# A change to a kernel

A Trainium2 kernel in raw Bass. Each change is traced through the code before it is run; then its result is given, and at the end why.

## The inputs

From the reference program:

~~~python
D_MODEL = 1024
BATCH = 1
SEQ = 256
DEPTH = 2
EPS = 1e-6
GLA_HEADS = 4
GLA_DK = 128
GLA_DV = 256
GLA_GATE_RANK = 16
GLA_GATE_TAU = 16.0
GLA_CHUNK = 64
GLA_PROJ = GLA_HEADS * (2 * GLA_DK + 2 * GLA_DV) + GLA_GATE_RANK
SWA_HEADS = 16
SWA_KV_HEADS = 4
SWA_GROUP = SWA_HEADS // SWA_KV_HEADS
SWA_HEAD_DIM = 64
SWA_WINDOW = 128
SWA_BLOCK = 128
ROT_DIM = SWA_HEAD_DIM // 4
ROPE_THETA = 500000.0
PEER_HEADS = 8
PEER_N_KEYS = 128
PEER_EXPERTS = PEER_N_KEYS * PEER_N_KEYS
PEER_TOPK = 16
PEER_QDIM = 256
PEER_BLOCK = 128
CHUNK = 64
Q_BLOCK = 128
D_FF = 4 * D_MODEL
A_HEADS = 4
A_DQK = 128
A_DV = D_MODEL // A_HEADS
B_HEADS = 8
B_NOPE = 128
B_ROPE = 64
B_VDIM = D_MODEL // B_HEADS
B_QLORA = 384
B_KVLORA = 256
ROPE_THETA_2 = 10000.0
N_A = DEPTH // 2
N_B = DEPTH - N_A
A_PROJ = A_HEADS * (2 * A_DQK + A_DV) + D_MODEL + 2 * A_HEADS
_drawn_inputs = setup_inputs
def setup_inputs(seed=0):
    out = dict(first_inputs(seed))
    for name, value in second_inputs(seed + 1).items():
        if name != "x":
            out[name + "_2"] = value
    return out
def setup_inputs(seed=0):
    import zlib
    import numpy as np
    out = dict(_drawn_inputs(seed))
    spreads = {}
    factors = {'norm_g': 3.314,
     'gla_b_g2': 4.359,
     'gla_norm_g': 7.062,
     'kv_mod_b': 6.407,
     'kv_norm_g': 8.0,
     'swa_sinks': 8.0,
     'mod_b_2': 2.682,
     'norm_g_2': 3.094,
     'a_head_norm_2': 8.0,
     'b_q_norm_2': 8.0,
     'kv_mod_b_2': 8.0,
     'kv_norm_2': 8.0,
     'kv_lora_norm_2': 8.0}
    for name, (base, spread) in spreads.items():
        noise = np.random.default_rng([zlib.crc32(name.encode()), seed]).standard_normal(out[name].shape)
        drawn = base * np.exp(spread * noise) if base else spread * noise
        out[name] = __import__('jax').numpy.asarray(drawn.astype(out[name].dtype))
    for name, factor in factors.items():
        out[name] = (out[name] * factor).astype(out[name].dtype)
    return out
~~~

## The kernel

This version passes the check below. Parts that the changes do not touch are left out, as marked.

~~~python
from contextlib import ExitStack
import numpy as np
import concourse.bass as bass
from concourse import mybir
from concourse.alu_op_type import AluOpType as ALU
ACT = mybir.ActivationFunctionType
AX = mybir.AxisListType.X
F32 = mybir.dt.float32
I32 = mybir.dt.int32
U32 = mybir.dt.uint32
F32R = mybir.dt.float32r
P = 128
D = 1024
DC = D // P
SEQ = 256
NT = SEQ // P
EPS = 1e-6
SLAB = 2048
RING = 2
BANK = 512
NEG = -1.0e30
H_GLA, DV = 4, 256
GATE_TAU = 16.0
CHUNK = 64
SWA_H, SWA_KV, SWA_D = 16, 4, 64
PEER_H, KEYS, TOPK = 8, 128, 16
N_EXP = KEYS * KEYS
HK = PEER_H * TOPK
LORA_Q, LORA_KV, NOPE, ROPE, MLA_H = 384, 256, 128, 64, 8
# ... lines 30 to 38 left out
START = {}
# ... lines 40 to 42 left out
    START[_name] = N_SLABS
# ... lines 44 to 49 left out
TILES = 128
TILE0 = {}
# ... lines 52 to 54 left out
        TILE0[_name] = _at
        _at += 2 * _n
STRIPS = 28
FIRST_STRIPS = 6
LOOP_STRIPS = 11
MOD1 = [0, 6]
KVMOD1 = 12
MOD2 = [14, 20]
KVMOD2 = 26
SH1, SC1, G1, SH2, SC2, G2 = range(6)
COLS = {}
N_COLS = 0
for _name, _n in [("c", 8), ("c2", 8), ("mod_b", STRIPS * 8), ("norm1", 32), ("kvn1", 8), ("fin", 8),
                  ("norm2", 64), ("kvn2", 8), ("b_g2", 4), ("qn", 3), ("kvl", 2), ("pos", 4)]:
    COLS[_name] = N_COLS
# ... lines 70 to 82 left out
def build(nc, io, marks):
    new_marks = {}
    with ExitStack() as ctx:
        def sb(name, shape, dt=F32):
            return ctx.enter_context(nc.sbuf_tensor(name, shape, dt))
        def sem(name):
            return ctx.enter_context(nc.semaphore(name))
# ... lines 90 to 93 left out
        gate = sb("gate", [P, KEYS * SEQ])
        ring = sb("ring", [P, RING, SLAB])
        small = sb("small", [P, 4224])
        cols = sb("cols", [P, N_COLS])
# ... lines 98 to 100 left out
        modc = sb("modc", [P, STRIPS, 8])
# ... lines 102 to 107 left out
        iota = sb("iota", [P, P])
        band = sb("band", [P, 2 * P])
        after = sb("after", [P, 2 * P])
# ... lines 111 to 114 left out
        ps = ctx.enter_context(nc.psum_tensor("ps", [P, 8, BANK], F32))
        pos_i = sb("pos_i", [P, 4], I32)
        q_i = sb("q_i", [P, NT * 40], I32)
        split_hi = sb("split_hi", [P, 2, D], F32R)
        split_lo = sb("split_lo", [P, 2, D], F32R)
# ... lines 120 to 123 left out
            hT_lo = scope.enter_context(nc.sbuf_tensor("hT_lo", [P, DC, SEQ], F32R))
            hT_hi = scope.enter_context(nc.sbuf_tensor("hT_hi", [P, DC, SEQ], F32R))
        mod_w = sb("mod_w", [P, 2, D])
        mod_acc = sb("mod_acc", [P, D])[:, :]
        gate_hi = sb("gate_hi", [P, 2, SEQ], F32R)
        gate_lo = sb("gate_lo", [P, 2, SEQ], F32R)
# ... lines 130 to 143 left out
        def bc(ap, *shape):
            return ap.to_broadcast([P, *shape])
        common = Area(gate)
# ... lines 147 to 150 left out
        LAYER = common.at
        vector_steps, scalar_steps, tensor_steps, gpsimd_steps = (
            sem("vector_steps"), sem("scalar_steps"), sem("tensor_steps"), sem("gpsimd_steps"))
# ... lines 154 to 160 stand in the diff
        sems = {"V": vector_steps, "A": scalar_steps, "T": tensor_steps, "G": gpsimd_steps, "S": slab_used, "L": lo_free}
        inputs_landed = sem("inputs_landed")
        gla_in_landed = sem("gla_inputs_landed")
        head_norm_landed = sem("head_norm_landed")
        first_mod_landed = [[sem(f"first_mod_landed_{q}{k}") for k in range(DC)] for q in ("scalar", "gpsimd")]
        first_mod_used = sem("first_mod_used")
        mod_landed = [sem("mod_landed0"), sem("mod_landed1")]
        mod_used = sem("mod_used")
        strip_added = sem("strip_added")
        strip_summed = sem("strip_summed")
        strip_stored = sem("strip_stored")
        u_drained = sem("u_drained")
        hot_rows, hot_cols = sem("hot_rows"), sem("hot_cols")
        hot_equal = sem("hot_equal")
        mlp_drained, mlp_squared, hid_made = sem("mlp_drained"), sem("mlp_squared"), sem("hid_made")
        routes_full = sem("routes_full")
        out_written = sem("out_written")
# ... lines 178 to 180 left out
            def step(self, mark=None):
                self.n += 1
                if mark:
                    new_marks[mark] = (self.key, self.n)
                return 1
            def wait_ge(self, semaphore, value):
                if self.seen.get(id(semaphore), 0) < value:
                    self.seen[id(semaphore)] = value
                    self.eng.wait_ge(semaphore, value)
        def when(mark):
            key, value = marks.get(mark, ("V", 1))
            return sems[key], value
# ... lines 193 to 196 left out
        def ps_reg(bank, col, n):
            return ps[:, bank, col:col + n]
# ... lines 199 to 220 left out
        mod_slots = [mod_w[:, k, :] for k in range(2)]
# ... lines 222 to 243 left out
        def first_mod_store(v, strips, bank):
            v.wait_ge(*when(f"first_strip{strips[1]}.sum"))
# ... lines 246 to 249 left out
        def strip_sum_tensor(acc, bank, at=0):
            for j in range(8):
                last = nc.tensor.matmul(ps[:, bank, at + j:at + j + 1], acc[:, j * P:(j + 1) * P], ones[:, 0:1],
                                        start=True, stop=True)
            return last
        def first_mod_tensor(t, strips, bank):
            for mark in free[bank]:
                t.wait_ge(*when(mark))
            for n, s in enumerate(strips):
                t.eng.wait_ge(first_mod_used, (s + 1) * DC)
# ... lines 260 to 287 stand in the diff
                v.wait_ge(vector_steps, v.n)
                nc.vector.tensor_tensor(diag, ident[:, :].unsqueeze(1).to_broadcast([P, 8, P]),
                                        source.unsqueeze(2).to_broadcast([P, 8, P]), ALU.mult) \
# ... lines 291 to 311 left out
        def stats_scalar(a, name, after, src=None, n=D, parts=NT):
# ... lines 313 to 359 left out
        def turned_vector(v, name, dst, mul=None, add=None, bank=0, chunks=DC, out=None):
# ... lines 361 to 372 left out
        def slab(t, s):
            for e in range(2):
                t.eng.wait_ge(slab_landed[s % RING][e], 16 * (s // RING + 1))
            return ring[:, s % RING, :]
        def gemm_T(t, name, weights, blocks, chunks, src, ready, bank=0, nbanks=4):
            per = min(blocks, 4 if chunks == 3 else SLAB // (chunks * P))
            for b in range(blocks):
# ... lines 380 to 385 left out
                for c in range(chunks):
                    for mark in ready(c):
                        t.wait_ge(*when(mark))
                    at = (b % per) * chunks * P + c * P
# ... lines 390 to 397 left out
        def gemm_M(t, name, weights, chunks, per, width, src, ready, bank=0):
# ... lines 399 to 403 left out
            for c in range(chunks):
# ... lines 405 to 408 left out
                for nb in range(nbs):
                    n = min(BANK, width - nb * BANK)
                    at = (c % per) * width + nb * BANK
# ... lines 412 to 422 left out
        def residual_vector(v, name, ready, bank=0, scale=None, returned=0):
            for i in range(NT):
                for nb in range(2):
                    b = bank + 2 * nb + i
                    cut = slice(nb * BANK, (nb + 1) * BANK)
# ... lines 428 to 599 left out
        def gla_scalar(a):
            for g in range(4):
                a.wait_ge(*when(f"gla_qk.full{g}"))
                dst = (q if g < 2 else k)[:, 2 * (g % 2):2 * (g % 2) + 2, :].rearrange("p a b -> p (a b)")
# ... lines 604 to 643 left out
        def gla_vector(v):
# ... lines 645 to 697 left out
            for n in range(NCH - 1):
                bk = 4 + 2 * (n % 2)
                v.wait_ge(*when(f"gla.kv{n}"))
                for h in range(H_GLA):
# ... lines 702 to 704 left out
                    else:
                        at = (n + 1) * CHUNK - 1
# ... lines 707 to 717 left out
            for i in range(NT):
                v.wait_ge(*when(f"gla.oc{i}0"))
                v.wait_ge(*when(f"gla.oc{i}1"))
                for h in range(H_GLA):
                    cut = slice(h * DV, (h + 1) * DV)
# ... lines 723 to 734 left out
        A = Area(small)
        e_sel = A.take(3, NT, HK)
        top_v = A.take(2 * PEER_H, TOPK)
        top_if = A.take(2 * PEER_H, TOPK)
# ... lines 739 to 743 left out
        c_pf = A.take(HK)
        match = A.take(4, TOPK, TOPK)
        s_left = cand2[:, 0:KEYS]
        assert A.at <= 4224
        B = Area(small)
        selT = B.take(3, SEQ)
        hot_c = [B.take(8, KEYS) for _ in range(2)]
        hot_r = [B.take(8, KEYS // 2) for _ in range(2)]
        assert B.at <= 4224
        def split_gemm_T(t, name, weights, blocks, hi, lo, nbanks=4):
# ... lines 754 to 776 left out
        def peer_score_tensor(t, l):
            split_gemm_T(t, f"pq{l}", f"peer_q{l}", 2 * PEER_H, hT_hi, hT_lo)
            for i in range(NT):
                for g in range(2 * PEER_H):
# ... lines 781 to 785 left out
                    ins = nc.tensor.matmul(ps[:, bk, (g % 4) * KEYS:(g % 4 + 1) * KEYS], peer_qT[:, g, i * P:(i + 1) * P],
# ... lines 787 to 789 left out
                        free[bk] = [f"sc{l}.out{i}{g // 4}"]
            for b in range(4):
                for mark in free[b]:
# ... lines 793 to 838 stand in the diff
                    for e in range(2):
# ... lines 840 to 859 stand in the diff
            a.wait_ge(x_kept, 16 * (l + 1))
            for c in range(DC):
                a.wait_ge(*when(f"n2_{l}.T{c}"))
                nc.scalar.activation(hT_hi[:, c, :], hT[:, c, :], ACT.Copy) \
                    .then_inc(scalar_steps, a.step(f"pq{l}.hi{c}"))
            for g in range(8):
                for e in range(2):
                    if g < 7:
                        split_hi_scalar(a, f"peer_q{l}", 0, g + 1, e)
                a.wait_ge(*when(f"pq{l}.full{g}"))
                nc.scalar.activation(peer_qT[:, 2 * g:2 * g + 2, :].rearrange("p a b -> p (a b)"),
                                     ps[:, g % 4, :], ACT.Copy).then_inc(scalar_steps, a.step(f"pq{l}.out{g}"))
            for i in range(NT):
                for g in range(4):
                    a.wait_ge(*when(f"sc{l}.full{i}{g}"))
                    nc.scalar.activation(scores[:, i, 4 * g:4 * g + 4, :].rearrange("p a b -> p (a b)"),
                                         ps[:, 4 + g, :], ACT.Copy).then_inc(scalar_steps, a.step(f"sc{l}.out{i}{g}"))
# ... lines 877 to 904 stand in the diff
            v.wait_ge(vector_steps, v.n)
            nc.vector.max_index(idx[:, 0:8], vals[:, 0:8], src).then_inc(vector_steps, v.step())
            nc.vector.match_replace(left, vals[:, 0:8], src, -3.0e38).then_inc(vector_steps, v.step())
# ... lines 908 to 911 left out
        def peer_choose_vector(v, l):
# ... lines 913 to 916 left out
            for i in range(NT):
# ... lines 918 to 922 left out
                nc.vector.tensor_copy(top_if, top_i).then_inc(vector_steps, v.step())
                for h in range(PEER_H):
# ... lines 925 to 931 left out
                    top16(v, cand, cand2, e_sel[:, 2, i, h * TOPK:(h + 1) * TOPK], c_i[:, h * TOPK:(h + 1) * TOPK])
                v.wait_ge(vector_steps, v.n)
                for part, (op, n) in enumerate(((ALU.logical_shift_right, 4), (ALU.bitwise_and, 15))):
                    nc.vector.tensor_scalar(c_part, c_i, n, None, op).then_inc(vector_steps, v.step())
                    v.wait_ge(vector_steps, v.n)
                    nc.vector.tensor_copy(c_pf, c_part).then_inc(vector_steps, v.step())
# ... lines 938 to 957 stand in the diff
                        v.wait_ge(vector_steps, v.n)
            w = e_sel[:, 2, :, :].rearrange("p t (h k) -> p (t h) k", k=TOPK)
            big = stat[:, 0:NT * PEER_H]
            nc.vector.tensor_copy(big.unsqueeze(2), w[:, :, 0:1]).then_inc(vector_steps, v.step())
            v.wait_ge(vector_steps, v.n)
            nc.vector.tensor_tensor(w, w, big.unsqueeze(2).to_broadcast([P, NT * PEER_H, TOPK]), ALU.subtract) \
                .then_inc(vector_steps, v.step(f"chosen{l}"))
            v.wait_ge(*when(f"weights{l}.exp"))
            nc.vector.tensor_reduce(big, w, AX, ALU.add).then_inc(vector_steps, v.step())
# ... lines 967 to 969 left out
            nc.vector.tensor_tensor(w, w, stat[:, 16:32].unsqueeze(2).to_broadcast([P, NT * PEER_H, TOPK]), ALU.mult) \
                .then_inc(vector_steps, v.step(f"weights{l}"))
            for i in range(NT):
# ... lines 973 to 975 left out
                nc.vector.tensor_copy(selT[:, :, i * P:(i + 1) * P],
                                      ps[:, 4 + i, 0:3 * P].rearrange("p (a b) -> p a b", a=3)) \
                    .then_inc(vector_steps, v.step(f"selT{l}"))
            v.wait_ge(vector_steps, v.n)
        def peer_turn_tensor(t, l):
            t.wait_ge(*when(f"weights{l}"))
            for i in range(NT):
                for mark in free[4 + i]:
                    t.wait_ge(*when(mark))
                for part in range(3):
                    ins = nc.tensor.transpose(ps[:, 4 + i, part * P:(part + 1) * P], e_sel[:, part, i, :], ident[:, :])
                ins.then_inc(tensor_steps, t.step(f"sel{l}.turned{i}"))
        GROUPS = SEQ // 8
        HALF = KEYS // 2
        def at(ap2d, i, step, off, n):
# ... lines 991 to 1055 stand in the diff
            t.eng.wait_ge(hot_cols, n_group + 1)
            t.eng.wait_ge(banks_free, n_group + 1)
            for n in range(8):
                ins = nc.tensor.matmul(ps[:, 5 + r % 2, n * HALF:(n + 1) * HALF], hot_c[r % 2][:, n, :],
                                       hot_r[r % 2][:, n, :], start=True, stop=True)
            ins.then_inc(routes_full, 1)
        def peer_out_tensor(t, l):
            t.eng.wait_ge(u_drained, (l + 1) * 68)
            for b in range(4):
                for n in range(4):
# ... lines 1066 to 1085 stand in the diff
                                                       start=False, stop=True, skip_group_check=True)
# ... lines 1087 to 1101 stand in the diff
            turn_name = f"peer{l}"
            for c in range(DC):
                b = 4 + 2 * (c // 4)
# ... lines 1105 to 1109 left out
                        ins.then_inc(tensor_steps, t.step(f"{turn_name}.back{2 * (c // 4) + i}"))
                        free[b + i] = [f"peer{l}.res.out{2 * (c // 4) + i}"]
            free[0] = free[1] = [f"peer{l}.y3"]
# ... lines 1113 to 1135 stand in the diff
                nc.scalar.activation(yT[:, 2 * b:2 * b + 2, :].rearrange("p a b -> p (a b)"), ps[:, b, :], ACT.Copy) \
                    .then_inc(scalar_steps, a.step(f"peer{l}.y{b}"))
        def peer_out_vector(v, l):
            v.eng.wait_ge(strip_stored, (l + 1) * LOOP_STRIPS)
            v.wait_ge(*when(f"peer{l}.full"))
            row_from_col(v, f"g2_{l}", modc[:, MOD1[l] + G2, :], 0, "V")
# ... lines 1142 to 1145 left out
        def double_norm_vector(v, name, gain, sc, sh, gain2, sc2, sh2, dst2):
# ... lines 1147 to 1149 left out
            nc.vector.scalar_tensor_tensor(out=scale_c[:, :], in0=modc[:, sc, :], scalar=1.0, in1=gain,
                                           op0=ALU.add, op1=ALU.mult).then_inc(vector_steps, v.step())
            nc.vector.scalar_tensor_tensor(out=scale_c2[:, :], in0=modc[:, sc2, :], scalar=1.0, in1=gain2,
                                           op0=ALU.add, op1=ALU.mult).then_inc(vector_steps, v.step())
# ... lines 1154 to 1240 left out
        def softmax_vector(v, at_, dst, scale, mask, sinks=None):
# ... lines 1242 to 1483 left out
        def mlstm_vector(v):
# ... lines 1485 to 1557 left out
            for i in range(NT):
                for h in range(H_GLA):
                    cut = slice(h * DV, (h + 1) * DV)
# ... lines 1561 to 1570 left out
        def mlp_tensor(t, l):
# ... lines 1572 to 1603 left out
            def step(i, first):
                for j in range(4):
                    t.eng.wait_ge(hid_made, i * 4 + (l * 16 + j + 1))
                    for e in range(2):
                        tile = TILE0[f"ffn2_{l}"] + 2 * j + e
                        c0 = 2 * j + e
                        t.eng.wait_ge(hi_made, i * 8 + (tile + 1))
                        for w, h in ((split_hi, hid_hi), (split_hi, hid_lo), (split_lo, hid_hi)):
                            if w is split_lo:
                                t.eng.wait_ge(lo_made, i * 8 + (tile + 1))
                            for nb in range(2):
                                for n in range(NT):
                                    src = h[:, 8 * i + c0, n * P:(n + 1) * P]
                                    ins = nc.tensor.matmul(ps[:, 4 + 2 * nb + n, :], src,
                                                           w[:, e, nb * BANK:(nb + 1) * BANK],
                                                           start=(first and c0 == 0 and h is hid_hi and w is split_hi),
                                                           stop=True, skip_group_check=True)
                                    if w is split_lo and nb == 0 and n == 0:
                                        ins.then_inc(hi_free, 1)
                        ins.then_inc(lo_free, 1)
# ... lines 1624 to 1628 left out
        def mlp_scalar(a, l, after_):
# ... lines 1630 to 1636 left out
            def drain(i, j):
                a.eng.wait_ge(lo_free, i * 8 + (TILE0[f"ffn1_{l}"] + 2 * j + 4))
                a.eng.wait_ge(hid_made, i * 4 + (l * 16 + j - 3))
                nc.scalar.activation(hid[:, j, :], ps[:, j, :], ACT.Relu).then_inc(mlp_drained, 1)
            def step(i):
                for j in range(4):
                    for e in range(2):
                        split_hi_scalar(a, f"ffn1_{l}", i, j, e)
                    if j:
                        drain(i, j - 1)
                    else:
                        drain(i - 1, 3)
# ... lines 1649 to 1815 left out
        def _(sp):
# ... lines 1817 to 1829 left out
            for k, (a, end, tiles) in enumerate(spans):
                for s in (a, a + 1):
                    for e in range(2):
                        if k:
                            before, _, tiles_before = spans[k - 1]
# ... lines 1835 to 1837 left out
                with sp.Fori(1, (end - a) // RING) as i:
                    for j in range(RING):
                        for e in range(2):
                            sp.wait_ge(*used_up(a, tiles, i * RING + (j - RING), e))
                            sp.dma_start(ring[:, (a + j) % RING, halves[e]],
                                         io["stream"][bass.ds(i * RING + (a + j), 1), :, halves[e]]
                                         .rearrange("a p n -> (a p) n")).then_inc(slab_landed[(a + j) % RING][e], 16)
                for s in range(a + (end - a) // RING * RING, end):
                    for e in range(2):
                        sp.wait_ge(*used_up(a, tiles, s - RING - a, e))
                        sp.dma_start(ring[:, s % RING, halves[e]], io["stream"][s, :, halves[e]]) \
                            .then_inc(slab_landed[s % RING][e], 16)
            key, n = marks.get("x.final", ("V", 1))
            sp.wait_ge(sems[key], n)
            sp.dma_start(io["out"], x[:, :, :]).then_inc(out_written, 16)
            sp.wait_ge(out_written, 16)
        @block.gpsimd
        def _(pool):
            g = Steps(pool, "G")
            constants_gpsimd(g)
            first_mod_loads(pool, range(2, FIRST_STRIPS))
            for free_at_first in (hi_free, lo_free, banks_free):
                pool.sem_inc(free_at_first, 2)
            for l in range(2):
                for i in range(NT):
# ... lines 1863 to 1871 stand in the diff
                pool.dma_start(x[:, :, :], io["x_kept"]).then_inc(x_back, 16)
            for name in ("ffn1_0", "ffn2_0", "ffn1_1", "ffn2_1"):
                split_lo_gpsimd(g, name, 0, 4)
        @block.scalar
        def _(act):
            a = Steps(act, "A")
            act.wait_ge(inputs_landed, ALL_INPUTS)
            nc.scalar.activation(c_act[:, :], cols[:, 0:16], ACT.Silu).then_inc(scalar_steps, a.step("c_act"))
# ... lines 1880 to 1916 left out
def pack(inputs):
    f = np.float32
    def T(w):
        k, n = w.shape
        b = w.reshape(k // P, P, n // P, P).transpose(2, 1, 0, 3).reshape(n // P, P, -1)
        per = 4 if k == LORA_Q else SLAB // b.shape[2]
# ... lines 1923 to 1962 left out
    def strips(w):
        return w.reshape(DC, P, -1, D).transpose(2, 0, 1, 3).reshape(-1, P, D)
    mod = np.concatenate([strips(g["mod_w"][0]), strips(g["mod_w"][1]), strips(g["kv_mod_w"]),
# ... lines 1966 to 1985 left out
def kernel(**inputs):
# ... lines 1987 to 1990 left out
    for _ in range(2):
        nc = bacc.Bacc("TRN2", target_bir_lowering=False, num_devices=1)
        io = {name: nc.dram_tensor(f"in_{name}", a.shape, mybir.dt.from_np(a.dtype), kind="ExternalInput").ap()
              for name, a in arrays.items()}
        io["out"] = nc.dram_tensor("out_x", (P, NT, D), F32, kind="ExternalOutput").ap()
        io["x_kept"] = nc.dram_tensor("x_kept", (P, NT, D), F32, kind="Internal").ap()
# ... lines 1997 to 2000 left out
~~~

## The check

Each version is built for the chip and then run in the instruction-level simulator with its race detector on. The run must end, and the outputs must be finite and agree with the reference within bounds. A version can fail by a data race, a semaphore race, a deadlock, NaN or inf, wrong values, a read of memory that it has not written, or a refusal by the build. The simulator fills memory that was never written with NaN and refuses most reads of bytes that still belong to an earlier tile.

## Change 1, to the kernel above

~~~diff
--- before.py
+++ after.py
@@ -154,7 +154,7 @@
         slab_landed = [[sem(f"slab_landed{j}_{e}") for e in range(2)] for j in range(RING)]
         slab_used = sem("slab_used")
         hi_made, lo_made = sem("hi_made"), sem("lo_made")
-        gate_lo_made = [sem("gate_lo_made_gpsimd"), sem("gate_lo_made_vector")]
+        gate_lo_made = sem("gate_lo_made")
         hi_free, lo_free = sem("hi_free"), sem("lo_free")
         banks_free = sem("routes_banks_free")
         x_kept, x_back = sem("x_kept"), sem("x_back")
@@ -260,28 +260,34 @@
                 strip_sum_tensor(first_acc[:, s % 2, :], bank, 8 * n) \
                     .then_inc(tensor_steps, t.step(f"first_strip{s}.sum"))
             free[bank] = [f"first_strip{strips[1]}"]
-        def strip_chunk_load(a, i, s0, k, head):
-            done = s0 - FIRST_STRIPS
-            if not (head and done == 0 and k < 2):
-                a.eng.wait_ge(mod_used, i * DC + (done * DC + k - 1))
-            a.eng.dma_start(mod_slots[k % 2], io["mod"][bass.ds(i * DC + (s0 * DC + k), 1), :, :]
-                            .rearrange("a p n -> (a p) n")).then_inc(mod_landed[k % 2], 16)
-        def strip_chunk_vector(v, i, s0, k, c0):
-            done = s0 - FIRST_STRIPS
-            v.eng.wait_ge(mod_landed[k % 2], i * 64 + (64 * done + 16 * (k // 2) + 16))
+        def strip_loads_gpsimd(pool, l):
+            def load(i, k):
+                pool.dma_start(mod_slots[k % 2], io["mod"][bass.ds(i * DC + ((FIRST_STRIPS + l * LOOP_STRIPS) * DC + k), 1), :, :]
+                               .rearrange("a p n -> (a p) n")).then_inc(mod_landed[k % 2], 16)
+            for k in range(DC):
+                if l or k >= 2:
+                    pool.wait_ge(mod_used, l * LOOP_STRIPS * DC + k - 1)
+                load(0, k)
+            with pool.Fori(1, LOOP_STRIPS) as i:
+                for k in range(DC):
+                    pool.wait_ge(mod_used, i * DC + (l * LOOP_STRIPS * DC + k - 1))
+                    load(i, k)
+        def strip_chunk_vector(v, l, n, k, c0):
+            strips = l * LOOP_STRIPS
+            v.eng.wait_ge(mod_landed[k % 2], n * 64 + (64 * strips + 16 * (k // 2) + 16))
             if k == 0:
                 ins = nc.vector.tensor_scalar(mod_acc, mod_slots[0], c_act[:, c0:c0 + 1], None, ALU.mult)
             else:
-                v.eng.wait_ge(mod_used, i * DC + (done * DC + k))
+                v.eng.wait_ge(mod_used, n * DC + (strips * DC + k))
                 ins = nc.vector.scalar_tensor_tensor(out=mod_acc, in0=mod_slots[k % 2],
                                                      scalar=c_act[:, c0 + k:c0 + k + 1], in1=mod_acc,
                                                      op0=ALU.mult, op1=ALU.add)
             ins.then_inc(mod_used, 1)
-        def strip_store_vector(v, i, s0):
-            v.eng.wait_ge(strip_summed, i + (s0 - FIRST_STRIPS + 1))
+        def strip_store_vector(v, s):
+            v.eng.wait_ge(strip_summed, s - (FIRST_STRIPS - 1))
             nc.vector.tensor_tensor(
-                modc[:, bass.ds(i + s0, 1), :].rearrange("p a n -> p (a n)"), ps_reg(4, 0, 8),
-                cols[:, bass.ds(i * 8 + (COLS["mod_b"] + 8 * s0), 8)], ALU.add).then_inc(strip_stored, 1)
+                modc[:, bass.ds(s, 1), :].rearrange("p a n -> p (a n)"), ps_reg(7, 0, 8),
+                cols[:, bass.ds(s * 8 + COLS["mod_b"], 8)], ALU.add).then_inc(strip_stored, 1)
         def row_from_col(v_or_t, name, source, bank, who):
             if who == "V":
                 v = v_or_t
@@ -793,46 +799,55 @@
                     t.wait_ge(*when(mark))
             first_tile = TILE0[f"u{l}"]
             def u_slab(i, j):
-                t.eng.wait_ge(u_drained, i * 4 + (l * 68 + j + 1))
+                t.eng.wait_ge(u_drained, i * 8 + (l * 68 + j + 1))
                 for e in range(2):
                     tile = first_tile + 2 * j + e
-                    out = ps[:, j, e * SEQ:(e + 1) * SEQ]
-                    t.eng.wait_ge(hi_made, i * 8 + (tile + 1))
+                    out = ps[:, j % 4, e * SEQ:(e + 1) * SEQ]
+                    t.eng.wait_ge(hi_made, i * 16 + (tile + 1))
                     for part in (hT_hi, hT_lo):
                         for c in range(DC):
                             nc.tensor.matmul(out, split_hi[:, e, c * P:(c + 1) * P], part[:, c, :],
                                              start=(part is hT_hi and c == 0), stop=False)
-                    t.eng.wait_ge(lo_made, i * 8 + (tile + 1))
+                    t.eng.wait_ge(lo_made, i * 16 + (tile + 1))
                     for c in range(DC):
                         ins = nc.tensor.matmul(out, split_lo[:, e, c * P:(c + 1) * P], hT_hi[:, c, :],
                                                start=False, stop=(c == DC - 1))
                         if c == 0:
                             ins.then_inc(hi_free, 1)
                     ins.then_inc(lo_free, 1)
-            with t.eng.Fori(0, 11) as i:
-                for j in range(4):
+            with t.eng.Fori(0, 3) as i:
+                for j in range(8):
                     u_slab(i, j)
-            for j in range(3):
-                u_slab(11, j)
+            for j in range(6):
+                u_slab(3, j)
             peer_turn_tensor(t, l)
-            u_slab(11, 3)
-            with t.eng.Fori(12, 16) as i:
-                for j in range(4):
-                    for r in range(2):
-                        routes_group_tensor(t, i * 8 + (2 * l * GROUPS + 2 * j + r - 96), r)
+            for j in range(6, 8):
+                u_slab(3, j)
+            def routed(i, first):
+                for j in range(8):
+                    routes_group_tensor(t, i * 8 + (2 * l * GROUPS + j - GROUPS), j % 2)
+                    if j == 0 and not first:
+                        strip_sum(t, i * DC + (88 * l - 32))
                     u_slab(i, j)
+            routed(4, True)
+            with t.eng.Fori(5, 8) as i:
+                routed(i, False)
             t.seen.clear()
-        def split_hi_scalar(a, name, i, j, e):
+        def strip_sum(t, chunks_used):
+            t.eng.wait_ge(mod_used, chunks_used)
+            strip_sum_tensor(mod_acc, 7).then_inc(strip_summed, 1)
+        def split_hi_scalar(a, name, i, j, e, per=4):
             tile = TILE0[name] + 2 * j + e
             s = START[name] + j
             slot = s % RING
             if name in ("v0", "v1"):
-                a.eng.wait_ge(lo_free, i * 8 + (tile + 1))
-                nc.scalar.activation(gate_hi[:, e, :], gate[:, bass.ds(i * (8 * SEQ) + (2 * j + e) * SEQ, SEQ)], ACT.Copy)
-            a.eng.wait_ge(slab_landed[slot][e], i * 32 + 16 * (s // RING + 1))
-            a.eng.wait_ge(hi_free, i * 8 + (tile + 1))
+                a.eng.wait_ge(lo_free, i * (2 * per) + (tile + 1))
+                nc.scalar.activation(gate_hi[:, e, :], at(gate, i, 2 * per * SEQ, (2 * j + e) * SEQ, SEQ), ACT.Copy)
+            a.eng.wait_ge(slab_landed[slot][e], i * (8 * per) + 16 * (s // RING + 1))
+            a.eng.wait_ge(hi_free, i * (2 * per) + (tile + 1))
             nc.scalar.activation(split_hi[:, e, :], ring[:, slot, e * D:(e + 1) * D], ACT.Copy).then_inc(hi_made, 1)
         def split_lo_gpsimd(g, name, i0, i1):
+            g.eng.wait_ge(lo_made, i0 * 8 + TILE0[name])
             with g.eng.Fori(i0, i1) as i:
                 for j in range(4):
                     slot = (START[name] + j) % RING
@@ -840,20 +855,18 @@
                         tile = TILE0[name] + 2 * j + e
                         g.eng.wait_ge(hi_made, i * 8 + (tile + 1))
                         g.eng.wait_ge(lo_free, i * 8 + (tile + 1))
-                        if name in ("v0", "v1") and i0 == 0:
-                            cut = gate[:, bass.ds(i * (8 * SEQ) + (2 * j + e) * SEQ, SEQ)]
-                            nc.gpsimd.tensor_tensor(gate_lo[:, e, :], cut, gate_hi[:, e, :].bitcast(F32),
-                                                    ALU.subtract).then_inc(gate_lo_made[0], 1)
                         nc.gpsimd.tensor_tensor(split_lo[:, e, :], ring[:, slot, e * D:(e + 1) * D],
                                                 split_hi[:, e, :].bitcast(F32), ALU.subtract).then_inc(lo_made, 1)
             g.seen.clear()
-        def gate_lo_vector(v, l, i, j, e):
-            tile = TILE0[f"v{l}"] + 2 * j + e
-            v.eng.wait_ge(hi_made, i * 8 + (tile + 1))
-            v.eng.wait_ge(lo_free, i * 8 + (tile + 1))
-            cut = gate[:, bass.ds(i * (8 * SEQ) + (2 * j + e) * SEQ, SEQ)]
-            nc.vector.tensor_tensor(gate_lo[:, e, :], cut, gate_hi[:, e, :].bitcast(F32), ALU.subtract) \
-                .then_inc(gate_lo_made[1], 1)
+        def split_lo_vector(v, name, i, j, e):
+            tile = TILE0[name] + 2 * j + e
+            v.eng.wait_ge(hi_made, i * 16 + (tile + 1))
+            v.eng.wait_ge(lo_free, i * 16 + (tile + 1))
+            if name in ("v0", "v1"):
+                nc.vector.tensor_tensor(gate_lo[:, e, :], at(gate, i, 16 * SEQ, (2 * j + e) * SEQ, SEQ),
+                                        gate_hi[:, e, :].bitcast(F32), ALU.subtract).then_inc(gate_lo_made, 1)
+            nc.vector.tensor_tensor(split_lo[:, e, :], ring[:, (START[name] + j) % RING, e * D:(e + 1) * D],
+                                    split_hi[:, e, :].bitcast(F32), ALU.subtract).then_inc(lo_made, 1)
         def peer_score_scalar(a, l):
             for e in range(2):
                 split_hi_scalar(a, f"peer_q{l}", 0, 0, e)
@@ -877,28 +890,29 @@
             for j in range(4):
                 nc.scalar.activation(stat[:, 60 + j:61 + j], zeros[:, 0:1], ACT.Copy).then_inc(u_drained, 1)
             def drain(i, j):
-                a.eng.wait_ge(lo_free, i * 8 + (TILE0[f"u{l}"] + 2 * j + 4))
-                nc.scalar.activation(gate[:, bass.ds(i * (8 * SEQ) + 2 * j * SEQ, 2 * SEQ)] if not isinstance(i, int)
-                                     else gate[:, i * 8 * SEQ + 2 * j * SEQ:i * 8 * SEQ + 2 * (j + 1) * SEQ],
-                                     ps[:, j, :], ACT.Gelu).then_inc(u_drained, 1)
+                a.eng.wait_ge(lo_free, i * 16 + (TILE0[f"u{l}"] + 2 * j + 4))
+                nc.scalar.activation(at(gate, i, 16 * SEQ, 2 * j * SEQ, 2 * SEQ), ps[:, j % 4, :], ACT.Gelu) \
+                    .then_inc(u_drained, 1)
             def step(i, first=False):
-                for j in range(4):
+                for j in range(8):
                     for e in range(2):
-                        split_hi_scalar(a, f"u{l}", i, j, e)
+                        split_hi_scalar(a, f"u{l}", i, j, e, 8)
                     if j:
                         drain(i, j - 1)
                     elif not first:
-                        drain(i - 1, 3)
+                        drain(i - 1, 7)
+                    if j == 4 and isinstance(i, int) and i == 3:
+                        a.wait_ge(*when(f"chosen{l}"))
+                        w = e_sel[:, 2, :, :].rearrange("p a b -> p (a b)")
+                        nc.scalar.activation(w, w, ACT.Exp).then_inc(scalar_steps, a.step(f"weights{l}.exp"))
             step(0, True)
-            with a.eng.Fori(1, 11) as i:
+            with a.eng.Fori(1, 3) as i:
                 step(i)
             a.seen.clear()
-            a.wait_ge(*when(f"chosen{l}"))
-            w = e_sel[:, 2, :, :].rearrange("p a b -> p (a b)")
-            nc.scalar.activation(w, w, ACT.Exp).then_inc(scalar_steps, a.step(f"weights{l}.exp"))
-            with a.eng.Fori(11, 16) as i:
+            step(3)
+            with a.eng.Fori(4, 8) as i:
                 step(i)
-            drain(15, 3)
+            drain(7, 7)
             a.seen.clear()
         def top16(v, src, left, vals, idx):
             nc.vector.max(vals[:, 0:8], src).then_inc(vector_steps, v.step())
@@ -938,20 +952,16 @@
                     v.wait_ge(vector_steps, v.n)
                     for hh in range(2):
                         cut = slice(hh * 64, hh * 64 + 64)
-                        for h in range(4):
-                            hg = 4 * hh + h
-                            nc.vector.tensor_tensor(
-                                match[:, h, :, :],
-                                c_pf[:, hg * TOPK:(hg + 1) * TOPK].unsqueeze(2).to_broadcast([P, TOPK, TOPK]),
-                                iota[:, 0:TOPK].unsqueeze(1).to_broadcast([P, TOPK, TOPK]), ALU.is_equal) \
-                                .then_inc(vector_steps, v.step())
+                        ranks = match.rearrange("p a b c -> p (a b) c")
+                        nc.vector.tensor_tensor(
+                            ranks, c_pf[:, cut].unsqueeze(2).to_broadcast([P, 4 * TOPK, TOPK]),
+                            iota[:, 0:TOPK].unsqueeze(1).to_broadcast([P, 4 * TOPK, TOPK]), ALU.is_equal) \
+                            .then_inc(vector_steps, v.step())
                         v.wait_ge(vector_steps, v.n)
-                        for h in range(4):
-                            hg = 4 * hh + h
-                            nc.vector.tensor_tensor(
-                                match[:, h, :, :], match[:, h, :, :],
-                                top_if[:, 2 * hg + part, :].unsqueeze(1).to_broadcast([P, TOPK, TOPK]), ALU.mult) \
-                                .then_inc(vector_steps, v.step())
+                        ids = top_if.rearrange("p (h q) k -> p h q k", q=2)[:, 4 * hh:4 * hh + 4, part, :]
+                        nc.vector.tensor_tensor(
+                            match, match, ids.unsqueeze(2).to_broadcast([P, 4, TOPK, TOPK]), ALU.mult) \
+                            .then_inc(vector_steps, v.step())
                         v.wait_ge(vector_steps, v.n)
                         nc.vector.tensor_reduce(e_sel[:, part, i, cut], match.rearrange("p a b c -> p (a b) c"),
                                                 AX, ALU.add).then_inc(vector_steps, v.step())
@@ -991,65 +1001,72 @@
             if isinstance(i, int):
                 return ap2d[:, i * step + off:i * step + off + n]
             return ap2d[:, bass.ds(i * step + off, n)]
-        def routes_group_vector(v, p, i, r, first):
-            if not (first and r < 2 and p == 0):
-                v.eng.wait_ge(routes_full, i * 4 + (p * GROUPS + r - 1))
+        def routes_group_vector(v, p, i, j, first):
+            r = j % 2
+            if not (first and j < 2 and p == 0):
+                v.eng.wait_ge(routes_full, i * 8 + (p * GROUPS + j - 1))
             keys = iota[:, (p % 2) * HALF:(p % 2 + 1) * HALF].unsqueeze(1).to_broadcast([P, 8, HALF])
-            part = [at(selT[:, n, :], i, 32, 8 * r, 8) for n in range(3)]
-            nc.vector.tensor_tensor(hot_r[r % 2], keys, part[0].unsqueeze(2).to_broadcast([P, 8, HALF]),
+            part = [at(selT[:, n, :], i, 64, 8 * j, 8) for n in range(3)]
+            nc.vector.tensor_tensor(hot_r[r], keys, part[0].unsqueeze(2).to_broadcast([P, 8, HALF]),
                                     ALU.is_equal).then_inc(hot_equal, 1)
-            nc.vector.tensor_tensor(hot_c[r % 2], iota[:, :].unsqueeze(1).to_broadcast([P, 8, KEYS]),
+            nc.vector.tensor_tensor(hot_c[r], iota[:, :].unsqueeze(1).to_broadcast([P, 8, KEYS]),
                                     part[1].unsqueeze(2).to_broadcast([P, 8, KEYS]), ALU.is_equal).then_inc(hot_cols, 1)
-            v.eng.wait_ge(hot_equal, i * 4 + (p * GROUPS + r + 1))
-            nc.vector.tensor_tensor(hot_r[r % 2], hot_r[r % 2], part[2].unsqueeze(2).to_broadcast([P, 8, HALF]),
+            v.eng.wait_ge(hot_equal, i * 8 + (p * GROUPS + j + 1))
+            nc.vector.tensor_tensor(hot_r[r], hot_r[r], part[2].unsqueeze(2).to_broadcast([P, 8, HALF]),
                                     ALU.mult).then_inc(hot_rows, 1)
-            if r:
-                routes_merge_vector(v, p, i, r - 1)
-            elif not first:
-                routes_merge_vector(v, p, i - 1, 3)
-        def routes_merge_vector(v, p, i, r):
-            v.eng.wait_ge(routes_full, i * 4 + (p * GROUPS + r + 1))
+        def routes_merge_vector(v, p, i, j):
+            v.eng.wait_ge(routes_full, i * 8 + (p * GROUPS + j + 1))
             gv = gate[:, :].rearrange("p (n t) -> p n t", t=SEQ)[:, (p % 2) * HALF:(p % 2 + 1) * HALF, :]
             if isinstance(i, int):
-                dst = gv[:, :, 32 * i + 8 * r:32 * i + 8 * r + 8]
+                dst = gv[:, :, 64 * i + 8 * j:64 * i + 8 * j + 8]
             else:
-                dst = gv[:, :, bass.ds(i * 32 + 8 * r, 8)]
-            nc.vector.tensor_tensor(dst, dst, ps[:, 5 + r % 2, :].rearrange("p (t n) -> p n t", t=8),
+                dst = gv[:, :, bass.ds(i * 64 + 8 * j, 8)]
+            nc.vector.tensor_tensor(dst, dst, ps[:, 5 + j % 2, :].rearrange("p (t n) -> p n t", t=8),
                                     ALU.mult).then_inc(banks_free, 1)
+        def routed_slab_vector(v, name, l, i, j, first, strip):
+            odd = name[0] == "v"
+            p = 2 * l + odd
+            routes_group_vector(v, p, i, j, first)
+            if first and j == 0 and not odd:
+                v.eng.wait_ge(lo_made, TILE0[name] + TILES // 2)
+            for e in range(2):
+                split_lo_vector(v, name, i, j + (0 if odd else 32), e)
+            if first and j == 1:
+                v.eng.wait_ge(u_drained, (l + 1) * 68 if odd else l * 68 + 4 + 32)
+            if j:
+                routes_merge_vector(v, p, i, j - 1)
+            elif not first:
+                routes_merge_vector(v, p, i - 1, 7)
+            if j == 0 and strip:
+                strip_store_vector(v, i + (strip - 1))
+            strip_chunk_vector(v, l, i + (4 if odd else 0), j, 0 if l == 0 else 8)
         def peer_routes_vector(v, l):
-            s0 = FIRST_STRIPS + l * LOOP_STRIPS
-            p = 2 * l
-            v.eng.wait_ge(u_drained, l * 68 + 4 + 32)
-            for r in range(4):
-                routes_group_vector(v, p, 0, r, True)
-            with v.eng.Fori(1, 8) as i:
-                for r in range(4):
-                    routes_group_vector(v, p, i, r, False)
-            routes_merge_vector(v, p, 7, 3)
-            p = 2 * l + 1
-            v.eng.wait_ge(u_drained, (l + 1) * 68)
-            def both(i, first):
-                for r in range(4):
-                    routes_group_vector(v, p, i, r, first)
-                    if r == 0 and not first:
-                        strip_store_vector(v, i - 1, s0)
-                    for k in (2 * r, 2 * r + 1):
-                        strip_chunk_vector(v, i, s0, k, 0 if s0 < MOD2[0] else 8)
-            both(0, True)
-            with v.eng.Fori(1, 8) as i:
-                both(i, False)
-            routes_merge_vector(v, p, 7, 3)
-            assert s0 + 8 == MOD2[0] or s0 > MOD2[0]
-            with v.eng.Fori(8, LOOP_STRIPS) as i:
-                for k in range(DC):
-                    gate_lo_vector(v, l, i, k // 2, k % 2)
-                    if k == 0:
-                        strip_store_vector(v, i - 1, s0)
-                    strip_chunk_vector(v, i, s0, k, 8)
-            strip_store_vector(v, LOOP_STRIPS - 1, s0)
-            with v.eng.Fori(LOOP_STRIPS, 16) as i:
-                for k in range(DC):
-                    gate_lo_vector(v, l, i, k // 2, k % 2)
+            assert FIRST_STRIPS + 8 == MOD2[0]
+            s0 = l * LOOP_STRIPS + FIRST_STRIPS
+            for j in range(8):
+                routed_slab_vector(v, f"u{l}", l, 0, j, True, 0)
+            with v.eng.Fori(1, 4) as i:
+                for j in range(8):
+                    routed_slab_vector(v, f"u{l}", l, i, j, False, s0)
+            routes_merge_vector(v, 2 * l, 3, 7)
+            for j in range(8):
+                routed_slab_vector(v, f"v{l}", l, 0, j, True, s0 + 4)
+            with v.eng.Fori(1, 4) as i:
+                for j in range(8):
+                    routed_slab_vector(v, f"v{l}", l, i, j, False, s0 + 4)
+            routes_merge_vector(v, 2 * l + 1, 3, 7)
+            with v.eng.Fori(4, 7) as i:
+                for j in range(8):
+                    for e in range(2):
+                        split_lo_vector(v, f"v{l}", i, j, e)
+                    if j == 0:
+                        strip_store_vector(v, i + (s0 + 3))
+                    strip_chunk_vector(v, l, i + 4, j, 8)
+            for j in range(8):
+                for e in range(2):
+                    split_lo_vector(v, f"v{l}", 7, j, e)
+                if j == 0:
+                    strip_store_vector(v, s0 + LOOP_STRIPS - 1)
             v.seen.clear()
         def routes_group_tensor(t, n_group, r):
             t.eng.wait_ge(hot_rows, n_group + 1)
@@ -1066,20 +1083,20 @@
                     nc.tensor.matmul(ps[:, b, n * P:(n + 1) * P], zeros[:, :], zeros[:, :], start=(n == 0), stop=True,
                                      skip_group_check=True)
             first_tile = TILE0[f"v{l}"]
-            done = l * LOOP_STRIPS
-            def body(i, strip, routes):
-                for j in range(4):
+            def body(i, routes):
+                for j in range(8):
                     if routes:
-                        routes_group_tensor(t, i * 4 + ((2 * l + 1) * GROUPS + j), j)
+                        routes_group_tensor(t, i * 8 + ((2 * l + 1) * GROUPS + j), j % 2)
+                    if j == 0:
+                        strip_sum(t, i * DC + (LOOP_STRIPS * DC * l + 32))
                     for e in range(2):
                         tile = first_tile + 2 * j + e
-                        t.eng.wait_ge(hi_made, i * 8 + (tile + 1))
+                        t.eng.wait_ge(hi_made, i * 16 + (tile + 1))
                         for w, g in ((split_hi, gate_hi), (split_hi, gate_lo), (split_lo, gate_hi)):
                             if g is gate_lo:
-                                half = 0 if routes else 1
-                                t.eng.wait_ge(gate_lo_made[half], i * 8 + (64 * (l - half) + 2 * j + e + 1))
+                                t.eng.wait_ge(gate_lo_made, i * 16 + (TILES * l + 2 * j + e + 1))
                             if w is split_lo:
-                                t.eng.wait_ge(lo_made, i * 8 + (tile + 1))
+                                t.eng.wait_ge(lo_made, i * 16 + (tile + 1))
                             for d in range(DC):
                                 ins = nc.tensor.matmul(ps[:, d // 2, (d % 2) * SEQ:(d % 2 + 1) * SEQ],
                                                        w[:, e, d * P:(d + 1) * P], g[:, e, :],
@@ -1087,15 +1104,10 @@
                                 if d == 0 and w is split_lo:
                                     ins.then_inc(hi_free, 1)
                         ins.then_inc(lo_free, 1)
-                if strip:
-                    t.eng.wait_ge(mod_used, i * DC + (done * DC + DC))
-                    strip_sum_tensor(mod_acc, 4).then_inc(strip_summed, 1)
-            with t.eng.Fori(0, 8) as i:
-                body(i, True, True)
-            with t.eng.Fori(8, LOOP_STRIPS) as i:
-                body(i, True, False)
-            with t.eng.Fori(LOOP_STRIPS, 16) as i:
-                body(i, False, False)
+            with t.eng.Fori(0, 4) as i:
+                body(i, True)
+            with t.eng.Fori(4, 8) as i:
+                body(i, False)
             t.seen.clear()
             new_marks[f"peer{l}.full"] = ("L", 2 + first_tile + TILES)
             t.eng.wait_ge(strip_stored, (l + 1) * LOOP_STRIPS)
@@ -1113,23 +1125,12 @@
             free[2] = free[3] = [f"peer{l}.y3"]
             row_from_col(t, f"g2_{l}", None, 0, "T")
         def peer_out_scalar(a, l):
-            v0 = FIRST_STRIPS + l * LOOP_STRIPS
-            a.eng.wait_ge(banks_free, (2 * l + 1) * GROUPS + 2)
-            for i0, i1 in ((0, 8), (8, LOOP_STRIPS), (LOOP_STRIPS, 16)):
-                if i0 == 8:
-                    a.eng.wait_ge(banks_free, (2 * l + 2) * GROUPS + 2)
-                if i0 == 0:
-                    for j in range(4):
+            for half in range(2):
+                a.eng.wait_ge(banks_free, (2 * l + 1 + half) * GROUPS + 2)
+                with a.eng.Fori(4 * half, 4 * half + 4) as i:
+                    for j in range(8):
                         for e in range(2):
-                            strip_chunk_load(a, 0, v0, 2 * j + e, True)
-                            split_hi_scalar(a, f"v{l}", 0, j, e)
-                    i0 = 1
-                with a.eng.Fori(i0, i1) as i:
-                    for j in range(4):
-                        for e in range(2):
-                            if i1 <= LOOP_STRIPS:
-                                strip_chunk_load(a, i, v0, 2 * j + e, False)
-                            split_hi_scalar(a, f"v{l}", i, j, e)
+                            split_hi_scalar(a, f"v{l}", i, j, e, 8)
             a.seen.clear()
             a.wait_ge(*when(f"peer{l}.full"))
             for b in range(4):
@@ -1863,9 +1864,8 @@
                     g.wait_ge(*when(f"n2_{l}.xn{i}"))
                 pool.dma_start(io["x_kept"], x[:, :, :]).then_inc(x_kept, 16)
                 split_lo_gpsimd(g, f"peer_q{l}", 0, 2)
-                split_lo_gpsimd(g, f"u{l}", 0, 16)
-                split_lo_gpsimd(g, f"v{l}", 0, 8)
-                split_lo_gpsimd(g, f"v{l}", 8, 16)
+                split_lo_gpsimd(g, f"u{l}", 0, 8)
+                strip_loads_gpsimd(pool, l)
                 g.wait_ge(*when(f"peer{l}.full"))
                 pool.wait_ge(strip_stored, (l + 1) * LOOP_STRIPS)
                 pool.wait_ge(x_kept, 16 * (l + 1))
~~~

### Trace

1. Hunks in order.
 - `gate_lo_made` becomes one semaphore.
 - Strip chunk loads move from the scalar queue to gpsimd (`strip_loads_gpsimd`). The strip chunk and store helpers get new indices, and the sum moves from PSUM bank 4 to bank 7.
 - `u_slab` and the v loops go from 4 to 8 slabs a trip. Strip sums start in the second half of u.
 - `split_hi_scalar` gets `per`. gpsimd does `split_lo` only for peer_q, u slabs 0..31 and the ffn parts, behind a new wait. `split_lo_vector` does the rest.
 - The scalar u loop moves the Exp to slab 28. The match step is fused.
 - Routes run 8 groups a trip, interleaved with splits and strips. Tensor v, scalar v and the gpsimd calls are regrouped.

2. Loads. `load(i,k)` fetches chunk m = 8i+k of a layer after `mod_used` ≥ 88l+m-1, so chunk m-2, the last reader of slot k%2, has finished. For l=0 only k=0,1 skip the wait. At l=1, k=0 the wait is 87, so chunks 0..86 are done, and chunk 86 held slot 0. Each slot gets 4 loads of 16 per strip. The vector wait `n*64 + (64*strips + 16*(k//2) + 16)` gives 16 for the first chunk and 704+16 for the first of layer 1. The Trainium skill's DMA page warns that two DMAs in flight on one semaphore can fill each other's count. Here each slot has its own semaphore, and its next load waits for use of the last, so that closes.

3. Strip numbering. Phase u uses n=i (0..3); v uses n=i+4 (4..7), then 8..10 in `Fori(4, 7)`: 11 strips. Stores: u i=1 stores s0; v i=0 stores s0+3; v i=4 stores s0+7; the tail stores s0+10. The store of s=6 waits `strip_summed` ≥ 1, and s=17 waits 12. Tensor sums: u i=5 waits 8 chunks, i=7 waits 24, v i=0 waits 32, v i=7 waits 88, so 3+8=11. c0 is 0 for layer 0 strips 6..13 and 8 for 14..16, which agrees with MOD2[0]=14.

4. Can chunk 0 overwrite `mod_acc` while tensor reads it? The store waits `strip_summed` before chunk 0 is issued at j=0. The next `strip_sum` waits for eight chunks issued after the store on the in-order vector queue, so bank 7 is read before it is rewritten.

5. Is bank 7 free at u i=5? Its last use is the scalar copy `sc{l}.out{i}3`. Tensor already waits `u_drained`, whose four primers scalar issues after those copies. Routes use banks 5 and 6, u uses 0..3. After v, tensor waits `strip_stored` before the back-transposes into 4..7.

6. u slabs. Slab n waits `u_drained` ≥ 68l+n+1. With four primers this means slab n-4 is drained, whose bank is n%4. Slabs 0..23 run in the loop, 24..29 follow, then the turn, then 30 and 31, then 32..63. Scalar `step(0)`, 1..2, `step(3)`, 4..7, `drain(7, 7)` drains 64. The `per=8` factors are 16 tiles and 64 per slot each trip, and 8 slabs over 2 slots ×16 is 64. peer_q and ffn keep 8 and 32.

7. Exp cycle? Scalar waits `chosen` at slab 28 after draining slab 27. Vector's choice needs only scores. Tensor waits `weights` after slab 29, and scalar needs only slab 27 from tensor before the Exp. No cycle.

8. Who raises `lo_made`? gpsimd raises u tiles 0..63; vector waits `TILE0[name] + TILES // 2`, that is +64, before its first split, then raises u 64..127 and v 0..127. gpsimd enters peer_q of layer 1 only after `lo_made` ≥ TILE0. Both handovers are ordered, so no mixed count can meet a wait. Slot `(START + j) % 2` is unchanged by +32.

9. Crossing into routes. Tensor slab 32 takes group 8·4-32=0, needing `banks_free` ≥ 1, primed with 2. Vector issues group 0, splits slab 32, chunk 0, group 1, splits slab 33, then waits `u_drained` ≥ 68l+36, slab 31 drained. Scalar performs that drain after splitting slab 32, whose tiles need only tiles 62 and 63 consumed. Tensor needs group 1 and `banks_free` ≥ 2 for slab 33: satisfied. Group 2 needs merge 0, issued at vector j=1; group 2 on vector waits `routes_full` ≥ 1. No cycle.

10. Middle trip, u i=5, j=0. Vector issues group 8, splits slab 40, merges group 7, waits for the store. Tensor issues group 8 with `banks_free` ≥ 9, meaning 7 merges beyond the primers, finished at the previous j=7. Then strip 0's chunks are complete and it sums before slab 40. The splits need tiles of slab 39 finished, which tensor did earlier. Last trip: merge (3,7) waits for 32 groups, and tensor issues group 31 ahead of slab 63.

11. v entry. Scalar waits `banks_free` (2l+1)·32+2; the last even merge precedes any v split on vector. `gate_hi` then reads the finished first half. Vector's `gate_lo` reads bytes its own merges wrote: the DRAIN alone does not make that safe, but `hi_made` comes from scalar after `banks_free`. Odd merges touch only the second half, after `u_drained` reaches (l+1)·68. Scalar waits (2l+2)·32+2 before slab 32, and group 31 is issued by tensor before slab 31, so that wait is reachable.

12. `gate_lo_made` counts 128 a layer; tensor waits 128l+16i+2j+e+1: exact. `gate_lo`, `split_lo` are rewritten after `lo_free` tile+1, two tiles back. `gate_hi`, `split_hi` are rewritten after tensor has waited on both vector results.

13. Hot buffers: group j waits `routes_full` through group j-2, same slot r. At `p>0` first groups wait for 32p-1, already merged. `hot_equal` guards the in-place multiply.

14. Match fusion. `c_pf[:, cut]` is 64 values against `iota` 16, giving [64,16]. `ids` picks row 2·(4hh+h)+part with steps (32,0,1), three free dims. The Trainium skill names `tensor_tensor`'s layout as three 3-D patterns, with partitions carried apart, so it fits. Waits stand between compare, multiply, reduce and reuse.

15. Removed scalar loads carried only `mod_used` waits, which gpsimd now holds. `used_up` is left out; nothing printed contradicts the earlier timing. Name `at` is defined before the closures run.

16. Weighing. Every count closes at first, middle and last trips. The riskiest new access is vector's `lo_made` takeover after gpsimd, closed by `v.eng.wait_ge(lo_made, TILE0[name] + TILES // 2)`. The remaining risk lies in the unprinted `used_up` and in aliases. The forecast is that the version passes.

Verdict before the run: it passes the check (chance of passing: 83 in 100).

### Result

The version failed with a data race.

~~~text
RaceCondition: Single-core race (core 0)
WRITE(mod_w) without proper synchronization with prior op READ(hT_lo) which is PE instruction #2237, but this WRITE is only synchronized with PE instructions through #2228. The current op is SDMA packets on SWDGE queue 0 (qPoolDynamic) engines 0,1,2,3,4,5,6,7,8,9,10,11,12,13,14,15 (#33 on engine 0).
Prior Instruction I-11618 :  PE Matmult out=[dt.float32@ps_set+1536:[[4096, 128], [1, 256]]] in=[dt.float32r@hT_lo_set:[[2048, 128], [1, 256]], dt.float32r@split_hi_set:[[2048, 128], [1, 128]]] start_tensor_calc=False stop_tensor_calc=False tile_size=(128, 128) tile_position=(0, 0) 
Current Instruction I-1065 :  PL DMACopy out=[dt.float32@mod_w_set:[[2048, 128], [1, 1024]]] in=[dt.float32@in_mod_set+6291456:[[1024, 128], [1, 1024]]] queue=qPoolDynamic mode=Copy oob_is_err=True cce_op=AluOpType.bypass single_packet=False ant_dge_precooked=False  update:S[mod_landed0]+=16
~~~

## Trying a fix

The message has a gpsimd-queue DMA write `mod_w` while PE matmul #2237 reads `hT_lo`; the writer is ordered only through PE #2228. `hT_lo` and `hT_hi` sit in an inner scope, and `mod_w`, `mod_acc`, `gate_hi` and `gate_lo` are made after it, so they likely take its bytes; `mod_w` has exactly the 2048 floats of `hT_lo`. The change starts strips at slab 32 of `u`, and `u_slab` reads both parts through slab 63. `load` waits at most for `mod_used`. `mod_acc`, written by Vector in that phase, likely lands on `hT_hi` likewise. A repair that keeps strips in `u` must supply bytes that are idle then. The last 3072 floats of `gate` are idle from the end of the choice until slab 58 drains. Three strips fit there; the other eight belong to `v`, loaded after `u_drained`.

~~~diff
--- before.py
+++ after.py
@@ -220,4 +220,7 @@
             return cols[:, COLS[name] + 8 * i:COLS[name] + 8 * i + 8]
         mod_slots = [mod_w[:, k, :] for k in range(2)]
+        early_at = KEYS * SEQ - 3 * D
+        early_slots = [gate[:, early_at + k * D:early_at + (k + 1) * D] for k in range(2)]
+        early_acc = gate[:, early_at + 2 * D:early_at + 3 * D]
         def first_mod_loads(eng, strips):
             for s in strips:
@@ -262,24 +265,29 @@
             free[bank] = [f"first_strip{strips[1]}"]
         def strip_loads_gpsimd(pool, l):
-            def load(i, k):
-                pool.dma_start(mod_slots[k % 2], io["mod"][bass.ds(i * DC + ((FIRST_STRIPS + l * LOOP_STRIPS) * DC + k), 1), :, :]
+            def load(i, k, slots):
+                pool.dma_start(slots[k % 2], io["mod"][bass.ds(i * DC + ((FIRST_STRIPS + l * LOOP_STRIPS) * DC + k), 1), :, :]
                                .rearrange("a p n -> (a p) n")).then_inc(mod_landed[k % 2], 16)
             for k in range(DC):
                 if l or k >= 2:
                     pool.wait_ge(mod_used, l * LOOP_STRIPS * DC + k - 1)
-                load(0, k)
-            with pool.Fori(1, LOOP_STRIPS) as i:
+                load(0, k, early_slots)
+            with pool.Fori(1, 3) as i:
                 for k in range(DC):
                     pool.wait_ge(mod_used, i * DC + (l * LOOP_STRIPS * DC + k - 1))
-                    load(i, k)
-        def strip_chunk_vector(v, l, n, k, c0):
+                    load(i, k, early_slots)
+            pool.wait_ge(u_drained, (l + 1) * 68)
+            with pool.Fori(3, LOOP_STRIPS) as i:
+                for k in range(DC):
+                    pool.wait_ge(mod_used, i * DC + (l * LOOP_STRIPS * DC + k - 1))
+                    load(i, k, mod_slots)
+        def strip_chunk_vector(v, l, n, k, c0, slots, acc):
             strips = l * LOOP_STRIPS
             v.eng.wait_ge(mod_landed[k % 2], n * 64 + (64 * strips + 16 * (k // 2) + 16))
             if k == 0:
-                ins = nc.vector.tensor_scalar(mod_acc, mod_slots[0], c_act[:, c0:c0 + 1], None, ALU.mult)
+                ins = nc.vector.tensor_scalar(acc, slots[0], c_act[:, c0:c0 + 1], None, ALU.mult)
             else:
                 v.eng.wait_ge(mod_used, n * DC + (strips * DC + k))
-                ins = nc.vector.scalar_tensor_tensor(out=mod_acc, in0=mod_slots[k % 2],
-                                                     scalar=c_act[:, c0 + k:c0 + k + 1], in1=mod_acc,
+                ins = nc.vector.scalar_tensor_tensor(out=acc, in0=slots[k % 2],
+                                                     scalar=c_act[:, c0 + k:c0 + k + 1], in1=acc,
                                                      op0=ALU.mult, op1=ALU.add)
             ins.then_inc(mod_used, 1)
@@ -828,5 +836,5 @@
                     routes_group_tensor(t, i * 8 + (2 * l * GROUPS + j - GROUPS), j % 2)
                     if j == 0 and not first:
-                        strip_sum(t, i * DC + (88 * l - 32))
+                        strip_sum(t, i * DC + (88 * l - 32), early_acc)
                     u_slab(i, j)
             routed(4, True)
@@ -834,7 +842,7 @@
                 routed(i, False)
             t.seen.clear()
-        def strip_sum(t, chunks_used):
+        def strip_sum(t, chunks_used, acc):
             t.eng.wait_ge(mod_used, chunks_used)
-            strip_sum_tensor(mod_acc, 7).then_inc(strip_summed, 1)
+            strip_sum_tensor(acc, 7).then_inc(strip_summed, 1)
         def split_hi_scalar(a, name, i, j, e, per=4):
             tile = TILE0[name] + 2 * j + e
@@ -1040,5 +1048,8 @@
             if j == 0 and strip:
                 strip_store_vector(v, i + (strip - 1))
-            strip_chunk_vector(v, l, i + (4 if odd else 0), j, 0 if l == 0 else 8)
+            if odd:
+                strip_chunk_vector(v, l, i + 3, j, 0 if l == 0 else 8, mod_slots, mod_acc)
+            elif not (isinstance(i, int) and i == 3):
+                strip_chunk_vector(v, l, i, j, 0 if l == 0 else 8, early_slots, early_acc)
         def peer_routes_vector(v, l):
             assert FIRST_STRIPS + 8 == MOD2[0]
@@ -1046,26 +1057,27 @@
             for j in range(8):
                 routed_slab_vector(v, f"u{l}", l, 0, j, True, 0)
+            with v.eng.Fori(1, 3) as i:
+                for j in range(8):
+                    routed_slab_vector(v, f"u{l}", l, i, j, False, s0)
+            for j in range(8):
+                routed_slab_vector(v, f"u{l}", l, 3, j, False, s0)
+            routes_merge_vector(v, 2 * l, 3, 7)
+            for j in range(8):
+                routed_slab_vector(v, f"v{l}", l, 0, j, True, 0)
             with v.eng.Fori(1, 4) as i:
                 for j in range(8):
-                    routed_slab_vector(v, f"u{l}", l, i, j, False, s0)
-            routes_merge_vector(v, 2 * l, 3, 7)
-            for j in range(8):
-                routed_slab_vector(v, f"v{l}", l, 0, j, True, s0 + 4)
-            with v.eng.Fori(1, 4) as i:
-                for j in range(8):
-                    routed_slab_vector(v, f"v{l}", l, i, j, False, s0 + 4)
+                    routed_slab_vector(v, f"v{l}", l, i, j, False, s0 + 3)
             routes_merge_vector(v, 2 * l + 1, 3, 7)
-            with v.eng.Fori(4, 7) as i:
+            def unrouted(i, c0):
                 for j in range(8):
                     for e in range(2):
                         split_lo_vector(v, f"v{l}", i, j, e)
                     if j == 0:
-                        strip_store_vector(v, i + (s0 + 3))
-                    strip_chunk_vector(v, l, i + 4, j, 8)
-            for j in range(8):
-                for e in range(2):
-                    split_lo_vector(v, f"v{l}", 7, j, e)
-                if j == 0:
-                    strip_store_vector(v, s0 + LOOP_STRIPS - 1)
+                        strip_store_vector(v, i + (s0 + 2))
+                    strip_chunk_vector(v, l, i + 3, j, c0, mod_slots, mod_acc)
+            unrouted(4, 0 if l == 0 else 8)
+            with v.eng.Fori(5, 8) as i:
+                unrouted(i, 8)
+            strip_store_vector(v, s0 + LOOP_STRIPS - 1)
             v.seen.clear()
         def routes_group_tensor(t, n_group, r):
@@ -1084,10 +1096,10 @@
                                      skip_group_check=True)
             first_tile = TILE0[f"v{l}"]
-            def body(i, routes):
+            def body(i, routes, strip=True):
                 for j in range(8):
                     if routes:
                         routes_group_tensor(t, i * 8 + ((2 * l + 1) * GROUPS + j), j % 2)
-                    if j == 0:
-                        strip_sum(t, i * DC + (LOOP_STRIPS * DC * l + 32))
+                    if j == 0 and strip:
+                        strip_sum(t, i * DC + (LOOP_STRIPS * DC * l + 24), mod_acc)
                     for e in range(2):
                         tile = first_tile + 2 * j + e
@@ -1105,8 +1117,10 @@
                                     ins.then_inc(hi_free, 1)
                         ins.then_inc(lo_free, 1)
-            with t.eng.Fori(0, 4) as i:
+            body(0, True, False)
+            with t.eng.Fori(1, 4) as i:
                 body(i, True)
             with t.eng.Fori(4, 8) as i:
                 body(i, False)
+            strip_sum(t, (l + 1) * LOOP_STRIPS * DC, mod_acc)
             t.seen.clear()
             new_marks[f"peer{l}.full"] = ("L", 2 + first_tile + TILES)
~~~

Three early strips use floats 29696 to 32767 of `gate`. Their last sum precedes slab 56 on PE, so the drain of slab 58, waiting on `lo_free`, follows it. Loads into `mod_w` wait for all 64 drains. Sums and stores stay 3 plus 8, and `c0` changes at strip 8. The new risks are a live tenant of the `gate` tail among the left-out areas, and the shifted counts around the three separately unrolled trips. The arithmetic closes, so a pass is likely. Chance of passing: 80 in 100.

The patched version passed the check.

The run confirms that the early strips can use the end of `gate` and that the shifted counts close in the simulator; the patched version was not run on a chip. It cures the fault and keeps three strips in `u`. The fourth moves to `v`, and loads into `mod_w` no longer overlap `u`. The shared bytes of `mod_acc` and the idle end of `gate` were inferred past left-out lines; no run tested either move alone.

## Why change 1 failed

Bytes taken over from a tensor of a closed scope need an order behind that tensor's last reader, not only behind the new tensor's own readers. The Trainium skill's overview says that engines synchronize only through semaphores. Pool's last guard before the loads was `lo_free` for tile 63 of u, with 2 of its count primed, so it ordered them behind tiles 0..61 only. Before the change, scalar issued them after `drain(15, 3)`. On a chip nothing printed orders the first loads after slabs 31..63, so `hT_lo` may be overwritten while still needed.

The trace in hindsight. Step 15 went wrong: "Removed scalar loads carried only `mod_used` waits, which gpsimd now holds." It listed the written wait but not the position. Its claim that nothing printed contradicts the earlier timing was false too: the printed drain and the scope lines of `hT_lo` and `hT_hi` do. Scalar had issued the loads in `peer_out_scalar`, after a drain that waits `lo_free` at 15·8 + 6 + 4 = 130 above the u base: all 128 tiles plus 2 primers.

Step 2 checked `mod_w` only against its own readers. Its counts hold, and the patched version keeps them, but no step asked whose bytes `mod_w` takes. The printed `scope.enter_context(nc.sbuf_tensor(...))` of `hT_lo` and `hT_hi` just before `mod_w = sb("mod_w", ...)` pointed at reuse.

Step 4 likewise tested `mod_acc` only against the strip sum. It is allocated next, so during u it likely lay over `hT_hi`; no run showed that. The patched version gives the early strips `early_acc` in its place. Step 16 mentioned aliases as a remaining risk but followed none.

To carry over. When a load moves to another queue or to an earlier phase, list the waits that its old position implied as well as those written beside it. For a buffer allocated after a narrower scope, also check the last reads and writes of that scope's tensors whose bytes it may take.
